# A change to a kernel

A Trainium2 kernel in Tile. Each change is traced through the code before it is run; then its result is given, and at the end why.

## The inputs

From the reference program:

~~~python
D_MODEL = 1024
BATCH = 1
SEQ = 1024
DEPTH = 1
DEC_BATCH = 1
DEC_SEQ = 64
PAST_LEN = 1024
CHUNK = 64
Q_BLOCK = 128
HEAD_DIM = 64
N_HEADS_A = 8
N_KV_A = 2
N_IDX_HEADS = 8
IDX_DIM = 64
TOPK_MAX = 256
N_HEADS_B = 8
MIX_WIDTH = (N_HEADS_A + N_HEADS_B) * HEAD_DIM
ROT_DIM = HEAD_DIM // 4
ROPE_THETA = 500000.0
D_FF = 2816
LN_EPS = 1e-5
ALPHA = (2.0 * DEPTH) ** 0.25
BETA = (8.0 * DEPTH) ** -0.25
COL_SIZES = (N_HEADS_A * HEAD_DIM, N_KV_A * HEAD_DIM, N_KV_A * HEAD_DIM,
             N_IDX_HEADS * IDX_DIM, IDX_DIM, N_IDX_HEADS,
             N_HEADS_B * HEAD_DIM, N_HEADS_B * HEAD_DIM, N_HEADS_B * HEAD_DIM, N_HEADS_B)
N_IN = sum(COL_SIZES)
kernel_name = "hybrid_dsa_fox_streaming_step"
_drawn_inputs = setup_inputs
def setup_inputs(seed: int = 0) -> dict:
    key = jax.random.key(seed)
    ks = jax.random.split(key, 24)
    f32 = jnp.float32
    nrm = lambda k, shape, scale: jax.random.normal(k, shape, f32) * scale
    cache_rows = (DEPTH, DEC_BATCH, PAST_LEN)
    return {
        "x_prompt": nrm(ks[0], (BATCH, SEQ, D_MODEL), 1.0),
        "x_sample": nrm(ks[1], (DEC_BATCH, DEC_SEQ, D_MODEL), 1.0),
        "cache_k_a": nrm(ks[2], cache_rows + (N_KV_A, HEAD_DIM), 1.0),
        "cache_v_a": nrm(ks[3], cache_rows + (N_KV_A, HEAD_DIM), 1.0),
        "cache_kidx_a": nrm(ks[4], cache_rows + (IDX_DIM,), 1.0),
        "cache_k_b": nrm(ks[5], cache_rows + (N_HEADS_B, HEAD_DIM), 1.0),
        "cache_v_b": nrm(ks[6], cache_rows + (N_HEADS_B, HEAD_DIM), 1.0),
        "cache_logf_b": jax.nn.log_sigmoid(jax.random.uniform(ks[7], cache_rows + (N_HEADS_B,), f32, 1.0, 5.0)
                                           + nrm(ks[8], cache_rows + (N_HEADS_B,), 1.0)),
        "w_in": nrm(ks[9], (DEPTH, D_MODEL, N_IN), D_MODEL ** -0.5),
        "b_f": jax.random.uniform(ks[10], (DEPTH, N_HEADS_B), f32, 1.0, 5.0),
        "w_out": nrm(ks[11], (DEPTH, MIX_WIDTH, D_MODEL), BETA * MIX_WIDTH ** -0.5),
        "ln1_g": 1.0 + nrm(ks[12], (DEPTH, D_MODEL), 0.05),
        "ln1_b": nrm(ks[13], (DEPTH, D_MODEL), 0.02),
        "ffn1_w_gate": nrm(ks[14], (DEPTH, D_MODEL, D_FF), D_MODEL ** -0.5),
        "ffn1_w_up": nrm(ks[15], (DEPTH, D_MODEL, D_FF), D_MODEL ** -0.5),
        "ffn1_w_down": nrm(ks[16], (DEPTH, D_FF, D_MODEL), BETA * D_FF ** -0.5),
        "ln2_g": 1.0 + nrm(ks[17], (DEPTH, D_MODEL), 0.05),
        "ln2_b": nrm(ks[18], (DEPTH, D_MODEL), 0.02),
        "ln3_g": 1.0 + nrm(ks[19], (DEPTH, D_MODEL), 0.05),
        "ln3_b": nrm(ks[20], (DEPTH, D_MODEL), 0.02),
        "ffn2_w_gate": nrm(ks[21], (DEPTH, D_MODEL, D_FF), D_MODEL ** -0.5),
        "ffn2_w_up": nrm(ks[22], (DEPTH, D_MODEL, D_FF), D_MODEL ** -0.5),
        "ffn2_w_down": nrm(ks[23], (DEPTH, D_FF, D_MODEL), BETA * D_FF ** -0.5),
    }
def setup_inputs(seed=0):
    import zlib
    import numpy as np
    out = dict(_drawn_inputs(seed))
    spreads = {}
    factors = {'cache_logf_b': 4.972, 'ln2_b': 2.862, 'ln3_b': 2.951}
    for name, (base, spread) in spreads.items():
        noise = np.random.default_rng([zlib.crc32(name.encode()), seed]).standard_normal(out[name].shape)
        drawn = base * np.exp(spread * noise) if base else spread * noise
        out[name] = __import__('jax').numpy.asarray(drawn.astype(out[name].dtype))
    for name, factor in factors.items():
        out[name] = (out[name] * factor).astype(out[name].dtype)
    return out
~~~

## The kernel

This version passes the check below. Parts that the changes do not touch are left out, as marked.

~~~python
from contextlib import ExitStack
import numpy as np
import concourse.bass as bass
import concourse.tile as tile
from concourse import mybir
from concourse._compat import with_exitstack
F32 = mybir.dt.float32
F32R = mybir.dt.float32r
F16 = mybir.dt.float16
I32 = mybir.dt.int32
AF = mybir.ActivationFunctionType
ALU = mybir.AluOpType
P = 128
D = 1024
KD = D // P
SEQ = 1024
DEC = 64
PAST = 1024
FF = 2816
NF = FF // P
NT = 9
GN = (384, 384, 320)
HD = 64
TOPK = 256
ALPHA = 2.0 ** 0.25
LN_EPS = 1e-5
NEG = -1.0e30
LOW = -3.0e38
BIG = 3.0e38
IDXW = 8.0 ** -0.5
C_QA, C_KA, C_VA, C_QI, C_KI, C_WI, C_QB, C_KB, C_VB, C_FB = (
    0, 512, 640, 768, 1280, 1344, 1352, 1864, 2376, 2888)
def rows_of(t):
    return P if t < 8 else DEC
@with_exitstack
def hybrid_step(ctx: ExitStack, tc: tile.TileContext, i, o):
    nc = tc.nc
    V, S, G, PE, DMA = nc.vector, nc.scalar, nc.gpsimd, nc.tensor, nc.sync
# ... lines 39 to 48 left out
    def w2(name):
        return i[name].rearrange("l a b -> (l a) b")
    cst = ctx.enter_context(tc.tile_pool(name="cst", bufs=1))
    xpool = ctx.enter_context(tc.tile_pool(name="xp", bufs=1))
    wp = ctx.enter_context(tc.tile_pool(name="wp", bufs=3))
    mp = ctx.enter_context(tc.tile_pool(name="mp", bufs=2))
    sp = ctx.enter_context(tc.tile_pool(name="sp", bufs=6))
    ps = ctx.enter_context(tc.tile_pool(name="ps", bufs=2, space=bass.MemoryType.PSUM))
    dp = ctx.enter_context(tc.tile_pool(name="dp", bufs=1, space=bass.MemoryType.DRAM))
    def big(name):
        return ps.tile([P, 1024], F32, tag="big", name=name, bufs=2)
    def sm(name):
        return ps.tile([P, 512], F32, tag="sm", name=name, bufs=4)
    ident = cst.tile([P, P], F32, name="ident")
    DMA.dma_start(ident, i["c_ident"])
    xh = [xpool.tile([P, KD, 384], F32R, name=f"xh{g}") for g in range(3)]
    xl = [xpool.tile([P, KD, 384 if g < 2 else 320], F32R, name=f"xl{g}") for g in range(3)]
    def f(ap):
        return ap.bitcast(F32)
    def split(hi, lo, src):
        S.copy(hi, src)
        V.tensor_tensor(lo, src, f(hi), ALU.subtract)
    def mm(out, lhsT, rhs, start, stop):
        PE.matmul(out, lhsT, rhs, start=start, stop=stop)
    def lhs(t, k):
        g, c = t // 3, (t % 3) * P
        hi = xh[g][:, k, c:c + P]
        return hi, (xl[g][:, k, c:c + P] if t < 8 else None)
    def to_xT(t, z):
        g, c, r = t // 3, (t % 3) * P, rows_of(t)
        for hf in range(2):
# ... lines 80 to 89 left out
    def wsplit(src, shape=None):
        st = wp.tile([P, 1024], F32, tag="st", name="wst")
        DMA.dma_start(st if shape is None else st.rearrange("p (a b) -> p a b", a=shape), src)
        wh = wp.tile([P, 1024], F32R, tag="wh", name="wh")
        wl = wp.tile([P, 1024], F32R, tag="wl", name="wl")
        split(wh, wl, st)
        return wh, wl
    def ffn_a(wg, wu, hT):
        for ff in range(NF):
# ... lines 99 to 115 left out
            for g in range(3):
                sg = mp.tile([P, 384], F32, tag="hsh", name="sg")
# ... lines 118 to 142 left out
    def h_split(hT):
        def get(g, k):
            n = GN[g]
            hh = mp.tile([P, 384], F32R, tag="hsh", name="hh")
            hl = mp.tile([P, 384], F32R, tag="hsl", name="hl")
            split(hh[:, :n], hl[:, :n], hT[g][:, k, :])
            if g == 2:
                G.tensor_copy(hh[:, 320:384], f(hl[:, 256:320]))
            return [(hh[:, j * P:(j + 1) * P], hl[:, j * P:(j + 1) * P] if 3 * g + j < 8 else None)
                    for j in range(3)]
        return get
    def layer_norm(t, z, acc, gt, bt):
        r = rows_of(t)
        for hf in range(2):
# ... lines 157 to 160 left out
        st = sp.tile([P, 2, 6], F32, tag="bst", name="bst")
        mv = sp.tile([P, 2], F32, tag="bmv", name="bmv")
        rs = sp.tile([P, 1], F32, tag="brs", name="brs")
        for hf in range(2):
            V.bn_stats(st[:r, hf, :], z[:r, hf * 512:(hf + 1) * 512])
        V.bn_aggr(mv[:r], st[:r])
        ve = sp.tile([P, 2], F32, tag="bve", name="bve")
# ... lines 168 to 176 left out
    def x_src(t):
        return x_p[t * P:(t + 1) * P, :] if t < 8 else x_s
    def load_gb(gt, bt, gn, bn):
        DMA.dma_start(gt, i[gn].to_broadcast([P, D]))
        DMA.dma_start(bt, i[bn].to_broadcast([P, D]))
    h1d = [dp.tile([P, D], F32, name=f"h1d{t}") for t in range(NT)]
    h2d = [dp.tile([P, D], F32, name=f"h2d{t}") for t in range(NT)]
    def ffn(wg, wu, wd, gn, bn, res, emit):
        with tc.tile_pool(name="hp", bufs=1) as hp:
            hT = [hp.tile([P, NF, GN[g]], F32, tag=f"hT{g}", name=f"hT{g}") for g in range(3)]
            ffn_a(wg, wu, hT)
            st = {}
            def pre(g):
                if g == 0:
                    zz = hp.tile([P, 8, D], F32, tag="hT0", name="zz")
                    st["zz"] = zz
                for j in range(3):
                    t = 3 * g + j
                    r = rows_of(t)
                    DMA.dma_start(st["zz"][:r, t % 6, :], res(t)[:r])
                if g == 0:
                    load_gb(st["zz"][:, 6, :], st["zz"][:, 7, :], gn, bn)
            def post(t, acc):
                z = st["zz"][:, t % 6, :]
                layer_norm(t, z, acc, st["zz"][:, 6, :], st["zz"][:, 7, :])
                emit(t, z)
            gemm_b(NF, h_split(hT), wd, pre, post)
    for t in range(NT):
        r = rows_of(t)
        xt = wp.tile([P, 1024], F32, tag="st", name="xt")
        DMA.dma_start(xt[:r], x_src(t))
        to_xT(t, xt)
    def emit1(t, z):
        r = rows_of(t)
        to_xT(t, z)
        DMA.dma_start(h1d[t][:r], z[:r])
    ffn(w2("ffn1_w_gate"), w2("ffn1_w_up"), w2("ffn1_w_down"), "ln1_g", "ln1_b", x_src, emit1)
    TT = SEQ + DEC
    qiT = [dp.tile([4, 2, P, P], F32, name=f"qiT{t}") for t in range(NT)]
    qaT = dp.tile([4, 2, P, TT], F32, name="qaT")
    qbT = dp.tile([4, 2, P, TT], F32, name="qbT")
    kaT = dp.tile([1, 2, P, TT], F32, name="kaT")
    kbT = dp.tile([4, 2, P, TT], F32, name="kbT")
    kacT = dp.tile([1, 2, P, PAST], F32, name="kacT")
    kbcT = dp.tile([4, 2, P, PAST], F32, name="kbcT")
    vaS = dp.tile([TT, 2, 2, HD], F32, name="vaS")
    vbS = dp.tile([TT, 8, 2, HD], F32, name="vbS")
    vacS = dp.tile([PAST, 2, 2, HD], F32, name="vacS")
    vbcS = dp.tile([PAST, 8, 2, HD], F32, name="vbcS")
    cumd_p = dp.tile([8, SEQ], F32, name="cumd_p")
    cumd_s = dp.tile([8, TT], F32, name="cumd_s")
    def oview(name, extra):
        return o[name].rearrange("l b s h d -> (l b s) (h d)" if extra else "l b s h -> (l b s) h")
    def out_rows(name_p, name_s, extra, t):
        if t < 8:
            return oview(name_p, extra)[t * P:(t + 1) * P, :]
        return oview(name_s, extra)
    OFF = {}
# ... lines 235 to 240 left out
    NSC = off
    ap_ = tc.tile_pool(name="att", bufs=1)
    att = ap_.__enter__()
    sc = att.tile([P, NSC], F32, name="sc")
    junk = att.tile([P, TT], F16, name="junk")
    csum = att.tile([P, TT], F16, name="csum")
    rope = att.tile([P, NT, 2, 8], F32, name="rope")
    DMA.dma_start(rope, i["c_rope"])
    caus = att.tile([P, P], F32, name="caus")
    DMA.dma_start(caus, i["c_causal"])
    causs = att.tile([P, DEC], F32, name="causs")
    DMA.dma_start(causs, i["c_causal_s"])
    chm = att.tile([P, 256], F32, name="chm")
    DMA.dma_start(chm, i["c_chunk"])
    fl = att.tile([P, NT, 32], F32, name="fl")
    G.memset(fl, 0.0)
    cq = att.tile([P, 8, 32], F32, name="cq")
    cqs = att.tile([P, 4], F32, name="cqs")
    bfb = att.tile([P, 8], F32, name="bfb")
    DMA.dma_start(bfb, i["b_f"].to_broadcast([P, 8]))
    pin_ = tc.tile_pool(name="pin", bufs=1)
    pin = pin_.__enter__()
    def rope_apply(t, ot, c0, nh):
        r = rows_of(t)
        v = ot[:r, c0:c0 + nh * HD].rearrange("p (h d) -> p h d", h=nh)
        x1, x2 = v[:, :, 0:8], v[:, :, 8:16]
        cosb = rope[:r, t, 0:1, :].to_broadcast([r, nh, 8])
        sinb = rope[:r, t, 1:2, :].to_broadcast([r, nh, 8])
        a = pin.tile([P, 4, 8], F32, tag="ra", name="ra", bufs=4)
        b = pin.tile([P, 4, 8], F32, tag="rb", name="rb", bufs=4)
        G.tensor_tensor(a[:r, :nh], x1, sinb, ALU.mult)
        G.tensor_tensor(b[:r, :nh], x2, sinb, ALU.mult)
        G.tensor_tensor(x1, x1, cosb, ALU.mult)
        G.tensor_tensor(x2, x2, cosb, ALU.mult)
        G.tensor_tensor(x1, x1, b[:r, :nh], ALU.subtract)
        G.tensor_tensor(x2, x2, a[:r, :nh], ALU.add)
    pend_h = []
    LAG = 2
    def flush(left=0):
        while len(pend_h) > 2 * left:
            pend_h.pop(0)()
    def load_w(c0, n, store, eng):
        def sp2(hi, lo, src):
            S.copy(hi, src)
            eng.tensor_tensor(lo, src, f(hi), ALU.subtract)
        if store == "w":
            us = []
            for u in range(2):
                st = wp.tile([P, 1024], F32, tag="st", name="wst")
                DMA.dma_start(st.rearrange("p (a b) -> p a b", a=4),
                              w_in[u * 512:(u + 1) * 512, c0:c0 + n].rearrange("(k p) c -> p k c", p=P))
                wh = wp.tile([P, 1024], F32R, tag="wh", name="wh")
                wl = wp.tile([P, 1024], F32R, tag="wl", name="wl")
                sp2(wh, wl, st)
                us.append((wh, wl))
            def wt(k):
                h, l = us[k // 4]
                s = slice((k % 4) * 256, (k % 4) * 256 + n)
                return h[:, s], l[:, s]
        else:
            iwh = pin.tile([P, KD, 328], F32R, tag="iwh", name="iwh")
            iwl = pin.tile([P, KD, 328], F32R, tag="iwl", name="iwl")
            for k0, kn in ((0, 3), (3, 3), (6, 2)):
                st = wp.tile([P, 1024], F32, tag="st", name="ist")
# ... lines 305 to 307 left out
            def wt(k):
                return iwh[:, k, :n], iwl[:, k, :n]
        return wt
    def in_proj(gi):
        c0, n, store, handle, hook = groups[gi][:5]
        if gi == 0:
            groups[0].append(load_w(c0, n, store, groups[0][5]))
        wt = groups[gi][6]
        for t in range(NT):
            r = rows_of(t)
            pt = sm(f"ip{c0}_{t}")
            for k in range(KD):
                hi, lo = lhs(t, k)
                a, b = wt(k)
                mm(pt[:, :n], hi, a, k == 0, False)
                mm(pt[:, :n], hi, b, False, lo is None and k == KD - 1)
                if lo is not None:
                    mm(pt[:, :n], lo, a, False, k == KD - 1)
            ot = pin.tile([P, 328], F32, tag="ot", name="ot", bufs=4)
            S.copy(ot[:r, :n], pt[:r, :n])
            if t == 8:
                o2 = pin.tile([P, 328], F32, tag="ot", name="o2", bufs=4)
                S.copy(o2[:r, :n], pt[64:128, :n])
                G.tensor_tensor(ot[:r, :n], o2[:r, :n], ot[:r, :n], ALU.add)
            if t == 2 and gi + 1 < len(groups):
                g2 = groups[gi + 1]
                g2.append(load_w(g2[0], g2[1], g2[2], g2[5]))
            flush(LAG)
            pend_h.append(lambda t=t, r=r, ot=ot: handle(t, r, ot))
            pend_h.append((lambda t=t: hook(t)) if hook is not None else (lambda: None))
    def tsplit(r, src, npair, scale, dst, c, cs, eng, name):
        pt = sm("ts" + name)
        for q in range(npair):
            PE.transpose(pt[:, q * r:(q + 1) * r], src[:r, c + q * P:c + (q + 1) * P], ident[:r, :r])
        w = npair * r
        hl = pin.tile([P, 2, 2, P], F32R, tag="hl", name="hl", bufs=2)
        hi, lo = hl[:, :npair, 0, :r], hl[:, :npair, 1, :r]
        pv = pt[:, :w].rearrange("p (a t) -> p a t", a=npair)
        S.activation(hi, pv, AF.Copy, scale=scale)
        if eng is V:
            V.scalar_tensor_tensor(lo, pv, scale, f(hi), ALU.mult, ALU.subtract)
        else:
            ft = pin.tile([P, 2, P], F32, tag="ft", name="ft", bufs=2)
            fv = ft[:, :npair, :r]
            S.activation(fv, pv, AF.Copy, scale=scale)
            G.tensor_tensor(lo, fv, f(hi), ALU.subtract)
        a0 = cs[0] // P
        DMA.dma_start(dst[a0:a0 + npair, :, :, cs[1]:cs[1] + r].rearrange("a s p t -> p (a s) t"),
                      f(hl[:, :npair, :, :r]).rearrange("p a s t -> p (a s) t"))
    def vsplit(r, src, nh, dst):
        vt = pin.tile([P, 4, 2, HD], F32R, tag="vt", name="vt", bufs=2)
        sv = src.rearrange("p (h d) -> p h d", h=nh)
        S.copy(vt[:r, :nh, 0, :], sv)
        G.tensor_tensor(vt[:r, :nh, 1, :], sv, f(vt[:r, :nh, 0, :]), ALU.subtract)
        DMA.dma_start(dst, f(vt[:r, :nh]))
    def h_qi(c):
        def h(t, r, ot):
            rope_apply(t, ot, 0, 4)
            tsplit(r, ot, 2, 1.0, qiT[t], 0, (c, 0), V, "qi")
        return h
    pidx_ = tc.tile_pool(name="pidx", bufs=1)
    pidx = pidx_.__enter__()
    kih = pidx.tile([P, TT], F32R, name="kih")
    kil = pidx.tile([P, TT], F32R, name="kil")
    kch = pidx.tile([P, PAST], F32R, name="kch")
    kcl = pidx.tile([P, PAST], F32R, name="kcl")
    wi_all = pidx.tile([P, NT, 8], F32, name="wi_all")
    def kdup(hi, lo, src):
        for c in (0, 64):
            S.copy(hi[c:c + 64], src)
            V.tensor_tensor(lo[c:c + 64], src, f(hi[c:c + 64]), ALU.subtract)
    def cached_kidx():
        kcd = pidx.tile([P, 8, HD], F32, tag="qs", name="kcd", bufs=2)
        DMA.dma_start(kcd, ck_i.rearrange("(a p) d -> p a d", p=P))
        for hf in range(2):
            pt = sm(f"kc{hf}")
            for q in range(4):
                PE.transpose(pt[:64, q * P:(q + 1) * P], kcd[:, 4 * hf + q, :], ident)
            cs = slice(hf * 512, (hf + 1) * 512)
            kdup(kch[:, cs], kcl[:, cs], pt[:64, :])
    def idx_scores(t):
        if t < 2:
            return
        r = rows_of(t)
        n = P * (t + 1)
        qs = pidx.tile([P, 8, P], F32R, tag="qs", name="qsi", bufs=2)
        for s in range(2):
            for c in ((0,) if t < 8 else (0, 64)):
                for hh in range(2):
                    DMA.dma_start(f(qs[64 * s:64 * s + 64, hh::2, c:c + r]),
                                  qiT[t][:, s, 64 * hh:64 * hh + 64, 0:r].rearrange("a d t -> d a t"))
        if t < 8:
            pieces = [(0, n, kih, kil, 0)]
        else:
            pieces = [(0, 1024, kch, kcl, 0), (1024, 64, kih, kil, 1024)]
        for d0, nn, kh_, kl_, s0 in pieces:
            dst = sc[:, OFF[t] + d0:OFF[t] + d0 + nn]
            for h in range(8):
                pq = big(f"iq{t}_{h}") if nn > 64 else sm(f"iq{t}_{h}_{d0}")
                for c in range(0, nn, 512):
                    w = min(512, nn - c)
                    mm(pq[:, c:c + w], qs[:, h, :], kh_[:, s0 + c:s0 + c + w], True, False)
                    mm(pq[:, c:c + w], qs[:, h, :], kl_[:, s0 + c:s0 + c + w], False, True)
                rt = wp.tile([P, 1024], F32, tag="st", name="rt")
                S.activation(rt[:, :nn], pq[:, :nn], AF.Relu)
                if h == 0:
                    V.tensor_scalar(dst, rt[:, :nn], wi_all[:, t, 0:1], None, ALU.mult)
                else:
                    V.scalar_tensor_tensor(dst, rt[:, :nn], wi_all[:, t, h:h + 1], dst, ALU.mult, ALU.add)
        if t < 8:
            G.memset(sc[0:64, OFF[t] + n - 64:OFF[t] + n], LOW)
    def h_ki(t, r, ot):
        rope_apply(t, ot, 0, 4)
        rope_apply(t, ot, 256, 1)
        DMA.dma_start(out_rows("new_kidx_p", "new_kidx_s", False, t), ot[:r, 256:320])
        tsplit(r, ot, 2, 1.0, qiT[t], 0, (256, 0), V, "qi")
        pk = sm(f"pk{t}")
        PE.transpose(pk[:64, :r], ot[:r, 256:320], ident[:r, :r])
        ks = slice(t * P, t * P + r)
        kdup(kih[:, ks], kil[:, ks], pk[:64, :r])
        for c in ((0,) if t < 8 else (0, 64)):
            V.tensor_scalar(wi_all[c:c + r, t, :], ot[:r, 320:328], IDXW, 0.125, ALU.mult, ALU.mult)
    entries = [(OFF[b], P * (b + 1)) for b in range(2, 8)] + [(OFF[8], TT)]
    NE = len(entries)
    def topk():
        cnt = att.tile([P, 8], F32, tag="cnt", name="cnt", bufs=1)
        ge = att.tile([P, 8], I32, tag="ge", name="ge", bufs=1)
        cur = att.tile([P, 8], I32, tag="cur", name="cur", bufs=1)
        cand = att.tile([P, 8], I32, tag="cand", name="cand", bufs=1)
        sgn = att.tile([P, 8], I32, tag="sgn", name="sgn", bufs=1)
        V.memset(cand, 0)
        V.memset(cur, 0)
        V.memset(cnt, 0.0)
        def count(op):
            for e, (of, n) in enumerate(entries):
                V.tensor_scalar(junk[:, :n], sc[:, of:of + n], cand[:, e:e + 1].bitcast(F32), None, op, ALU.add,
                                accum_out=cnt[:, e:e + 1])
        count(ALU.is_ge)
        V.tensor_scalar(sgn, cnt, float(TOPK), -1.0, ALU.is_lt, ALU.mult)
        V.tensor_scalar(cand, sgn, 1 << 30, None, ALU.bitwise_xor)
        for b in range(30, -1, -1):
            count(ALU.is_ge)
            V.tensor_scalar(ge, cnt, float(TOPK), None, ALU.is_ge)
            V.scalar_tensor_tensor(cur, ge, b, cur, ALU.logical_shift_left, ALU.bitwise_or)
            if b > 0:
                V.scalar_tensor_tensor(cand, cur, 1 << (b - 1), sgn, ALU.bitwise_or, ALU.bitwise_xor)
            else:
                V.tensor_tensor(cand, cur, sgn, ALU.bitwise_xor)
        count(ALU.is_gt)
        V.tensor_scalar(cnt, cnt, -1.0, float(TOPK), ALU.mult, ALU.add)
        for e, (of, n) in enumerate(entries):
            s = sc[:, of:of + n]
            th = cand[:, e:e + 1].bitcast(F32)
            V.tensor_scalar(junk[:, :n], s, th, None, ALU.is_equal)
            V.tensor_tensor_scan(csum[:, :n], junk[:, :n], junk[:, :n], 0.0, ALU.add, ALU.max)
            V.scalar_tensor_tensor(junk[:, :n], csum[:, :n], cnt[:, e:e + 1], junk[:, :n], ALU.is_le, ALU.mult)
            V.scalar_tensor_tensor(s, s, th, junk[:, :n], ALU.is_gt, ALU.add)
            V.tensor_scalar(s, s, -NEG, NEG, ALU.mult, ALU.add)
    def put(name, t, zc, ap):
        DMA.dma_start(out_rows(name + "_p", name + "_s", True, t)[:, zc:zc + ap.shape[1]], ap)
    def rows(d, t, h0, nh):
        return d[t * P:t * P + rows_of(t), h0:h0 + nh]
    def h_kb(half):
        def h(t, r, ot):
            put("new_k_b", t, half * 256, ot[:r, 0:256])
            tsplit(r, ot, 2, 1.0, kbT, 0, (half * 256, t * P), G, "kb")
        return h
    def h_qb(half):
        def h(t, r, ot):
            tsplit(r, ot, 2, 0.125, qbT, 0, (half * 256, t * P), G, "qb")
        return h
    def h_vb(half):
        def h(t, r, ot):
            put("new_v_b", t, half * 256, ot[:r, 0:256])
            vsplit(r, ot[:r, 0:256], 4, rows(vbS, t, 4 * half, 4))
            if half:
                G.tensor_tensor(fl[:r, t, 0:8], ot[:r, 256:264], bfb[:r], ALU.add)
        return h
    def h_qa(half):
        def h(t, r, ot):
            rope_apply(t, ot, 0, 4)
            tsplit(r, ot, 2, 0.125, qaT, 0, (half * 256, t * P), G, "qa")
        return h
    def h_kva(t, r, ot):
        rope_apply(t, ot, 0, 2)
        put("new_k_a", t, 0, ot[:r, 0:128])
        put("new_v_a", t, 0, ot[:r, 128:256])
        tsplit(r, ot, 1, 1.0, kaT, 0, (0, t * P), G, "ka")
        vsplit(r, ot[:r, 128:256], 2, rows(vaS, t, 0, 2))
    cached = {}
    def cached_load(a):
        rs_ = slice(a * P, (a + 1) * P)
        ck = pc.tile([P, 512], F32, tag="clk", name="clk")
        DMA.dma_start(ck.rearrange("p (h d) -> p h d", h=8), ck_b[rs_])
        cv = pc.tile([P, 512], F32, tag="clv", name="clv")
        DMA.dma_start(cv.rearrange("p (h d) -> p h d", h=8), cv_b[rs_])
        ca = pc.tile([P, 256], F32, tag="cla", name="cla")
        DMA.dma_start(ca[:, 0:128].rearrange("p (h d) -> p h d", h=2), ck_a[rs_])
        DMA.dma_start(ca[:, 128:256].rearrange("p (h d) -> p h d", h=2), cv_a[rs_])
        cached[a] = (ck, cv, ca)
    def cached_kv(t):
        if t < 8:
            cached_load(t)
        if t >= 1:
            a = t - 1
            rs_ = slice(a * P, (a + 1) * P)
            ck, cv, ca = cached.pop(a)
            for hf in range(2):
                tsplit(P, ck, 2, 1.0, kbcT, hf * 256, (hf * 256, a * P), G, "kbc")
                vsplit(P, cv[:, hf * 256:hf * 256 + 256], 4, vbcS[rs_, 4 * hf:4 * hf + 4])
            tsplit(P, ca, 1, 1.0, kacT, 0, (0, a * P), G, "kac")
            vsplit(P, ca[:, 128:256], 2, vacS[rs_])
    def log_sigmoid_cum():
        mul, add = ALU.mult, ALU.add
        a = plf.tile([P, NT, 8], F32, tag="ls_a", name="ls_a", bufs=1)
        e = plf.tile([P, NT, 8], F32, tag="ls_e", name="ls_e", bufs=1)
        q = plf.tile([P, NT, 8], F32, tag="ls_q", name="ls_q", bufs=1)
        x = fl[:, :, 0:8]
        V.scalar_tensor_tensor(a, x, -1.0, x, mul, ALU.max)
        S.activation(e, a, AF.Exp, scale=-1.0)
        V.tensor_scalar(q, e, 2.0, None, add)
        V.reciprocal(q, q)
        V.tensor_tensor(e, e, q, mul)
        V.tensor_tensor(q, e, e, mul)
        V.tensor_scalar(a, q, 1.0 / 17, 1.0 / 15, mul, add)
        for c in (13, 11, 9, 7, 5, 3):
            V.tensor_tensor(a, a, q, mul)
            V.tensor_scalar(a, a, 1.0 / c, None, add)
        V.tensor_tensor(a, a, q, mul)
        V.tensor_tensor(a, a, e, mul)
        V.tensor_tensor(a, a, e, add)
        V.tensor_scalar(x, x, 0.0, None, ALU.min)
        V.scalar_tensor_tensor(x, a, -2.0, x, mul, add)
        for t in range(NT):
            DMA.dma_start(out_rows("new_logf_p", "new_logf_s", False, t), fl[:rows_of(t), t, 0:8])
        cf = plf.tile([P, 8, 32], F32, name="cf")
        G.memset(cf, 0.0)
        DMA.dma_start(cf[:, :, 0:8], clf.rearrange("(a p) h -> p a h", p=P))
        lt = plf.tile([32, TT], F32, name="lt")
        cm = plf.tile([32, TT], F32, name="cm")
        for kind in range(2):
            src = fl if kind == 0 else cf
            for hf in range(2):
                pt = sm(f"lf{kind}_{hf}")
                for q4 in range(4):
                    PE.transpose(pt[:32, q4 * P:(q4 + 1) * P], src[:, 4 * hf + q4, :], ident)
                V.tensor_copy(lt[:, hf * 512:(hf + 1) * 512], pt[:32, :])
            n = SEQ
            if kind == 1:
                pt = sm("lf_n")
                PE.transpose(pt[:32, :DEC], fl[:DEC, 8, :], ident[:DEC, :DEC])
                V.tensor_copy(lt[:, SEQ:TT], pt[:32, :DEC])
                n = TT
            V.tensor_tensor_scan(cm[:, :n], lt[:, :n], lt[:, :n], 0.0, ALU.add, ALU.bypass)
            DMA.dma_start((cumd_p if kind == 0 else cumd_s), cm[:8, :n])
            if kind == 0:
                for hf in range(2):
                    pt = sm(f"cq{hf}")
                    for q4 in range(4):
                        b = 4 * hf + q4
                        PE.transpose(pt[:, q4 * 32:(q4 + 1) * 32], cm[:, b * P:(b + 1) * P], ident[:32, :32])
                    V.tensor_copy(cq[:, 4 * hf:4 * hf + 4, :].rearrange("p a b -> p (a b)"), pt[:, :128])
        for hh in range(2):
            for j in range(4):
                DMA.dma_start(cqs[64 * hh:64 * hh + 64, j:j + 1],
                              cumd_s[2 * j + hh:2 * j + hh + 1, SEQ:TT].rearrange("a b -> b a"))
    groups = [
        [C_QI, 256, "w", h_qi(0), None, V],
        [C_QI + 256, 328, "p", h_ki, None, V],
        [C_KB, 256, "w", h_kb(0), lambda t: idx_scores(t) if t < 5 else None, V],
        [C_VB + 256, 264, "p", h_vb(1), lambda t: idx_scores(5 + t // 2) if t % 2 == 0 and t < 8 else None, V],
        [C_VB, 256, "w", h_vb(0), None, G],
        [C_QB, 256, "p", h_qb(0), None, G],
        [C_KB + 256, 256, "w", h_kb(1), None, G],
        [C_QB + 256, 256, "p", h_qb(1), cached_kv, G],
        [C_QA, 256, "w", h_qa(0), None, G],
        [C_QA + 256, 256, "p", h_qa(1), None, G],
# ... lines 585 to 589 left out
        in_proj(gi)
    flush()
    pidx_.__exit__(None, None, None)
    plf_ = tc.tile_pool(name="plf", bufs=1)
    plf = plf_.__enter__()
    log_sigmoid_cum()
    plf_.__exit__(None, None, None)
    pc_ = tc.tile_pool(name="pc", bufs=3)
    pc = pc_.__enter__()
    for gi in range(5, 11):
        in_proj(gi)
    flush()
    pc_.__exit__(None, None, None)
    pin_.__exit__(None, None, None)
    pf_ = tc.tile_pool(name="pf", bufs=2)
    pf = pf_.__enter__()
    def trow(tT, s, row):
        return tT[row // P, s, row % P:row % P + HD, :]
    def make_k(tT, row, cT):
        kh = pf.tile([P, TT], F32R, tag="kh", name="kh")
        kl = pf.tile([P, TT], F32R, tag="kl", name="kl")
        for s, k in ((0, kh), (1, kl)):
            for c in (0, 64):
                if cT is None:
                    DMA.dma_start(f(k[c:c + 64, 0:SEQ]), trow(tT, s, row)[:, 0:SEQ])
                else:
                    DMA.dma_start(f(k[c:c + 64, 0:PAST]), trow(cT, s, row))
                    DMA.dma_start(f(k[c:c + 64, PAST:TT]), trow(tT, s, row)[:, SEQ:TT])
        return kh, kl
    def make_q(tT, row):
        qs = pf.tile([P, SEQ], F32R, tag="qs", name="qs")
        for s in range(2):
            DMA.dma_start(f(qs[64 * s:64 * s + 64, :]), trow(tT, s, row)[:, 0:SEQ])
        return qs
    def make_v(vS, h, vc):
        vs = pf.tile([P, NT, 2, HD], F32R, tag="vs", name="vs")
        DMA.dma_start(f(vs[:, 0:8]), (vS[0:SEQ] if vc is None else vc)[:, h].rearrange("(a p) s d -> p a s d", p=P))
        if vc is not None:
            DMA.dma_start(f(vs[:DEC, 8]), vS[SEQ:TT, h])
        return vs
    def vst(vs, kt):
        r = rows_of(kt)
        return vs[:r, kt, :, :].rearrange("p a b -> p (a b)")
    def softmax_tail(e, n, mx):
        su = sp.tile([P, 1], F32, tag="su", name="su")
        S.activation(e[:, :n], e[:, :n], AF.Exp, bias=mx, scale=-1.0, accum_out=su)
        V.reciprocal(su, su)
        G.tensor_scalar(e[:, :n], e[:, :n], su, 1.0, ALU.mult, ALU.mult)
    ecnt = [0]
    def e_tile():
        ecnt[0] += 1
        m = ecnt[0] % 9
        if m < 3:
            return pf.tile([P, 1024], F32, tag="e", name="e", bufs=3)
        return wp.tile([P, 1024], F32, tag="st" if m % 2 else "wh", name="e")
    def attn_soft(ht, qp, ops, bias):
        kh, kl, qs = ops["kh"], ops["kl"], ops["qs"]
        es = []
        for b in (2 * qp, 2 * qp + 1):
            n = P * (b + 1)
            pq = big(f"pq{ht}_{b}")
            for c in range(0, n, 512):
                w = min(512, n - c)
                mm(pq[:, c:c + w], qs[:, b * P:(b + 1) * P], kh[:, c:c + w], True, False)
                mm(pq[:, c:c + w], qs[:, b * P:(b + 1) * P], kl[:, c:c + w], False, True)
            e = e_tile()
            mx = sp.tile([P, 1], F32, tag="mx", name="mx")
            bi = bias(b, n, e)
            V.tensor_tensor_reduce(e[:, :n], pq[:, :n], bi, -1.0, BIG, ALU.add, ALU.min, mx)
            softmax_tail(e, n, mx)
            es.append(e)
        return es
    def attn_pv(ht, qp, ops, es):
        vs = ops["vs"]
        kx, pb = ht // 2, 64 * (ht % 2)
        acc = sm(f"acc{ht}_{qp}")
        b0, b1 = 2 * qp, 2 * qp + 1
        for k2 in range(0, b1 + 1, 2):
            last = k2 == b0
            pt = sm(f"pt{ht}_{qp}_{k2}")
            lst = [(es[0], k2), (es[1], k2)] + ([] if last else [(es[0], k2 + 1)]) + [(es[1], k2 + 1)]
            for m, (e, kt) in enumerate(lst):
                PE.transpose(pt[:, m * P:(m + 1) * P], e[:, kt * P:(kt + 1) * P], ident)
            w = len(lst) * P
            pp = wp.tile([P, 1024], F32R, tag="wl", name="pp")
# ... lines 675 to 682 left out
        tm = mp.tile([P, 384], F32, tag="hsh", name="tm")
# ... lines 684 to 692 left out
    def sample_soft(kx, kvs, q_src, bias):
        shared = kvs[0] is kvs[1]
        tT, row = q_src
        qs = pf.tile([P, 2, P], F32R, tag="qss", name="qss")
# ... lines 697 to 702 left out
        pq = big(f"sq{kx}")
# ... lines 704 to 710 left out
        e = pf.tile([P, TT], F32, tag="es", name="es", bufs=1)
        mx = sp.tile([P, 2], F32, tag="mx2", name="mx2")
# ... lines 713 to 718 left out
    def sample_pv(kx, kvs, e):
# ... lines 720 to 722 left out
        for k4 in range(0, NT, 4):
# ... lines 724 to 729 left out
            pp = wp.tile([P, 1024], F32R, tag="wl", name="spp")
            split(pp[:r, :w], pp[:r, 512:512 + w], pt[:r, :w])
            pps.append(pp)
        for h in ((0,) if shared else (0, 1)):
            n0, n1 = (0, 128) if shared else (64 * h, 64 * h + 64)
            for kt in range(NT):
                r, m, pp = rows_of(kt), kt % 4, pps[kt // 4]
                for hl in range(2):
                    mm(acc[:, n0:n1], vst(kvs[h][2], kt), pp[:r, hl * 512 + m * P + n0:hl * 512 + m * P + n1],
                       kt == 0 and hl == 0, kt == NT - 1 and hl == 1)
        tm = mp.tile([P, 384], F32, tag="hsh", name="stm")
        for h in range(2):
            pr = slice(64 * h, 64 * h + 64)
            S.copy(tm[pr, 0:64], acc[64:128, 64 * h:64 * h + 64])
            V.tensor_tensor(tm[pr, 0:64], acc[0:64, 64 * h:64 * h + 64], tm[pr, 0:64], ALU.add)
        split(xh[2][:, kx, 256:320], xl[2][:, kx, 256:320], tm[:, 0:64])
        G.tensor_copy(xh[2][:, kx, 320:384], f(xl[2][:, kx, 256:320]))
    def bias_b(h, cb):
        def bias(b, n, e):
            G.tensor_scalar(e[:, :n], cb[:, :n], -1.0, cq[:, b, h:h + 1], ALU.mult, ALU.add)
            G.tensor_tensor(e[:, n - P:n], e[:, n - P:n], caus, ALU.add)
            return e[:, :n]
        return bias
    def bias_a(b, n, e):
        if b >= 2:
            return sc[:, OFF[b]:OFF[b] + n]
        return chm[:, 256 - n:256]
    def prep_b(h):
        def prep(ops):
            ops["kh"], ops["kl"] = make_k(kbT, h * HD, None)
            ops["qs"] = make_q(qbT, h * HD)
            ops["vs"] = make_v(vbS, h, None)
            cb = pf.tile([P, TT], F32, tag="cb", name="cb")
            DMA.dma_start(cb[:, :SEQ], cumd_p[h:h + 1, :].to_broadcast([P, SEQ]))
            ops["bias"] = bias_b(h, cb)
        return prep
    kva = {}
    def prep_a(h):
        def prep(ops):
            kv = h // 4
            if h % 4 == 0:
                kva[kv] = make_k(kaT, kv * HD, None) + (make_v(vaS, kv, None),)
            ops["kh"], ops["kl"], ops["vs"] = kva[kv]
            ops["qs"] = make_q(qaT, h * HD)
            ops["bias"] = bias_a
        return prep
    def prep_bs(j):
        def prep(ops):
            kvs = []
            cb = pf.tile([P, TT], F32, tag="cb", name="cbs")
            for hh in range(2):
                h = 2 * j + hh
                kvs.append(make_k(kbT, h * HD, kbcT) + (make_v(vbS, h, vbcS),))
                DMA.dma_start(cb[64 * hh:64 * hh + 64, :], cumd_s[h:h + 1, :].to_broadcast([64, TT]))
            ops["kvs"] = kvs
            def bias(e):
                G.tensor_scalar(e, cb, -1.0, cqs[:, j:j + 1], ALU.mult, ALU.add)
                G.tensor_tensor(e[:, SEQ:TT], e[:, SEQ:TT], causs, ALU.add)
                return e
            ops["bias"] = bias
        return prep
    def prep_as(kv):
        def prep(ops):
            one = make_k(kaT, kv * HD, kacT) + (make_v(vaS, kv, vacS),)
            ops["kvs"] = (one, one)
            ops["bias"] = lambda e: sc[:, OFF[8]:OFF[8] + TT]
        return prep
    def u_prompt(ht, qp, ops):
        return (lambda: attn_soft(ht, qp, ops, ops["bias"]), lambda es: attn_pv(ht, qp, ops, es))
    def u_sample(kx, src, ops):
        return (lambda: sample_soft(kx, ops["kvs"], src, ops["bias"]), lambda e: sample_pv(kx, ops["kvs"], e))
    jobs = []
    for j in range(4):
# ... lines 803 to 805 left out
        ops = {}
        jobs.append((prep_bs(j), ops, [u_sample(4 + j, (qbT, 2 * j * HD), ops)]))
    for kv in range(2):
        for h in range(4 * kv, 4 * kv + 4):
            ops = {}
            jobs.append((prep_a(h), ops, [u_prompt(h, qp, ops) for qp in range(4)]))
        ops = {}
        jobs.append((prep_as(kv), ops, [u_sample(j, (qaT, 2 * j * HD), ops)
                                        for j in (2 * kv, 2 * kv + 1)]))
    AHEAD = 2
    NB_JOBS = 12
    flat = [(jn, un) for jn, (_, _, units) in enumerate(jobs) for un in range(len(units))]
    prepped = 0
    pend = []
    for fi, (jn, un) in enumerate(flat):
        look = flat[min(len(flat) - 1, fi + 2)][0]
        while prepped <= max(look, jn):
            jobs[prepped][0](jobs[prepped][1])
            prepped += 1
        if jn == NB_JOBS and un == 0:
            topk()
        soft, pv = jobs[jn][2][un]
        pend.append((pv, soft()))
        if len(pend) > AHEAD:
            p, es = pend.pop(0)
            p(es)
    for p, es in pend:
        p(es)
    pf_.__exit__(None, None, None)
    ap_.__exit__(None, None, None)
    with tc.tile_pool(name="pl", bufs=1) as pl:
        gt = pl.tile([P, D], F32, name="gt")
        bt = pl.tile([P, D], F32, name="bt")
        load_gb(gt, bt, "ln2_g", "ln2_b")
        zt = pl.tile([P, NT, D], F32, name="zt")
        def pre(g):
            for t in range(3 * g, 3 * g + 3):
                r = rows_of(t)
                DMA.dma_start(zt[:r, t, :], h1d[t][:r])
        def post(t, acc):
            z = zt[:, t, :]
            layer_norm(t, z, acc, gt, bt)
            to_xT(t, z)
            r = rows_of(t)
            DMA.dma_start(h2d[t][:r], z[:r])
# ... lines 851 to 853 left out
    def emit2(t, z):
        r = rows_of(t)
        DMA.dma_start(yp[t * P:(t + 1) * P, :] if t < 8 else ys, z[:r])
    ffn(w2("ffn2_w_gate"), w2("ffn2_w_up"), w2("ffn2_w_down"), "ln3_g", "ln3_b", lambda t: h2d[t], emit2)
_INS = ['x_prompt', 'x_sample', 'cache_k_a', 'cache_v_a', 'cache_kidx_a', 'cache_k_b', 'cache_v_b', 'cache_logf_b',
        'w_in', 'b_f', 'w_out', 'ln1_g', 'ln1_b', 'ffn1_w_gate', 'ffn1_w_up', 'ffn1_w_down',
        'ln2_g', 'ln2_b', 'ln3_g', 'ln3_b', 'ffn2_w_gate', 'ffn2_w_up', 'ffn2_w_down']
_OUTS = [('y_prompt', (1, 1024, 1024)), ('y_sample', (1, 64, 1024)),
# ... lines 862 to 873 left out
    causal = np.where(a[None, :] <= a[:, None], 0.0, NEG).astype(f32)
# ... lines 875 to 884 left out
def kernel(**inputs):
# ... lines 886 to 892 left out
    for name, a in arrays.items():
        i[name] = nc.dram_tensor(name, a.shape, mybir.dt.from_np(a.dtype), kind="ExternalInput").ap()
    for name, shape in _OUTS:
        o[name] = nc.dram_tensor(name, shape, F32, kind="ExternalOutput").ap()
# ... lines 897 to 901 left out
~~~

## The check

Each version is built for the chip and then run in the instruction-level simulator with its race detector on. The run must end, and the outputs must be finite and agree with the reference within bounds. A version can fail by a data race, a semaphore race, a deadlock, NaN or inf, wrong values, a read of memory that it has not written, or a refusal by the build. The simulator fills memory that was never written with NaN and refuses most reads of bytes that still belong to an earlier tile. Tile gives a tile its slot at its first write; tiles of one tag take their slots in the order in which the code first writes them, while other ready work may be reordered; a deadlock over slots is found when the kernel is built. The race detector takes semaphore waits and drains, with what follows from them, as order. Queue order serves between TensorE's matmuls and transposes, except in the row-tile case below; on another engine it does not order a compute instruction's write after an earlier compute instruction's read, whatever the distance. It also counts as data races, when nothing orders them, two engines on one PSUM bank and 32-partition quadrant, reads included; two matmuls from different row tiles of one tiling mode into one bank and quadrant; and two Pool instructions in which different Q7 cores both read or both write the same 16 partitions, the cores being counted from each operand's start partition. A wait on an engine's compute instruction covers its earlier compute instructions. Most reads of SBUF or PSUM bytes last written under another tensor's name are refused, padding included.

## Change 1, to the kernel above

~~~diff
--- before.py
+++ after.py
@@ -248,6 +248,10 @@
     DMA.dma_start(rope, i["c_rope"])
     caus = att.tile([P, P], F32, name="caus")
     DMA.dma_start(caus, i["c_causal"])
+    identr = att.tile([P, P], F32R, name="identr")
+    V.tensor_copy(identr, ident)
+    causr = att.tile([P, P], F32R, name="causr")
+    V.tensor_copy(causr, caus)
     causs = att.tile([P, DEC], F32, name="causs")
     DMA.dma_start(causs, i["c_causal_s"])
     chm = att.tile([P, 256], F32, name="chm")
@@ -276,6 +280,9 @@
         G.tensor_tensor(x2, x2, a[:r, :nh], ALU.add)
     pend_h = []
     LAG = 2
+    N1 = 20
+    hp_ = [pin]
+    hb = [2, 2]
     def flush(left=0):
         while len(pend_h) > 2 * left:
             pend_h.pop(0)()
@@ -340,14 +347,14 @@
         for q in range(npair):
             PE.transpose(pt[:, q * r:(q + 1) * r], src[:r, c + q * P:c + (q + 1) * P], ident[:r, :r])
         w = npair * r
-        hl = pin.tile([P, 2, 2, P], F32R, tag="hl", name="hl", bufs=2)
+        hl = hp_[0].tile([P, 2, 2, P], F32R, tag="hl", name="hl", bufs=hb[0])
         hi, lo = hl[:, :npair, 0, :r], hl[:, :npair, 1, :r]
         pv = pt[:, :w].rearrange("p (a t) -> p a t", a=npair)
         S.activation(hi, pv, AF.Copy, scale=scale)
         if eng is V:
             V.scalar_tensor_tensor(lo, pv, scale, f(hi), ALU.mult, ALU.subtract)
         else:
-            ft = pin.tile([P, 2, P], F32, tag="ft", name="ft", bufs=2)
+            ft = hp_[0].tile([P, 2, P], F32, tag="ft", name="ft", bufs=hb[1])
             fv = ft[:, :npair, :r]
             S.activation(fv, pv, AF.Copy, scale=scale)
             G.tensor_tensor(lo, fv, f(hi), ALU.subtract)
@@ -355,7 +362,7 @@
         DMA.dma_start(dst[a0:a0 + npair, :, :, cs[1]:cs[1] + r].rearrange("a s p t -> p (a s) t"),
                       f(hl[:, :npair, :, :r]).rearrange("p a s t -> p (a s) t"))
     def vsplit(r, src, nh, dst):
-        vt = pin.tile([P, 4, 2, HD], F32R, tag="vt", name="vt", bufs=2)
+        vt = hp_[0].tile([P, 4, 2, HD], F32R, tag="vt", name="vt", bufs=hb[1])
         sv = src.rearrange("p (h d) -> p h d", h=nh)
         S.copy(vt[:r, :nh, 0, :], sv)
         G.tensor_tensor(vt[:r, :nh, 1, :], sv, f(vt[:r, :nh, 0, :]), ALU.subtract)
@@ -429,32 +436,70 @@
             V.tensor_scalar(wi_all[c:c + r, t, :], ot[:r, 320:328], IDXW, 0.125, ALU.mult, ALU.mult)
     entries = [(OFF[b], P * (b + 1)) for b in range(2, 8)] + [(OFF[8], TT)]
     NE = len(entries)
+    on_act = (5, 6)
     def topk():
-        cnt = att.tile([P, 8], F32, tag="cnt", name="cnt", bufs=1)
-        ge = att.tile([P, 8], I32, tag="ge", name="ge", bufs=1)
-        cur = att.tile([P, 8], I32, tag="cur", name="cur", bufs=1)
-        cand = att.tile([P, 8], I32, tag="cand", name="cand", bufs=1)
-        sgn = att.tile([P, 8], I32, tag="sgn", name="sgn", bufs=1)
+        def st(name, dt):
+            return att.tile([P, 8], dt, tag=name, name=name, bufs=1)
+        cnt, kth, neg = st("cnt", F32), st("kth", F32), st("neg", F32)
+        ge, cur, cand, sgn, low, t16 = (st(n, I32) for n in ("ge", "cur", "cand", "sgn", "low", "t16"))
         V.memset(cand, 0)
         V.memset(cur, 0)
         V.memset(cnt, 0.0)
-        def count(op):
-            for e, (of, n) in enumerate(entries):
+        V.memset(kth, float(TOPK))
+        for e in on_act:
+            V.memset(kth[:, e:e + 1], float(2 * TOPK - 1 - entries[e][1]))
+        def count(op, es):
+            for e in es:
+                of, n = entries[e]
                 V.tensor_scalar(junk[:, :n], sc[:, of:of + n], cand[:, e:e + 1].bitcast(F32), None, op, ALU.add,
                                 accum_out=cnt[:, e:e + 1])
-        count(ALU.is_ge)
+        def count_act():
+            V.tensor_scalar(neg[:, a0:a1], cand[:, a0:a1].bitcast(F32), -1.0, None, ALU.mult)
+            for e in on_act:
+                of, n = entries[e]
+                S.activation(csum[:, :n], sc[:, of:of + n], AF.Sign, bias=neg[:, e:e + 1], scale=1.0,
+                             accum_out=cnt[:, e:e + 1])
+        a0, a1 = (min(on_act), max(on_act) + 1) if on_act else (0, 0)
+        every = range(NE)
+        by_dve = [e for e in every if e not in on_act]
+        count(ALU.is_ge, every)
         V.tensor_scalar(sgn, cnt, float(TOPK), -1.0, ALU.is_lt, ALU.mult)
         V.tensor_scalar(cand, sgn, 1 << 30, None, ALU.bitwise_xor)
+        yield
         for b in range(30, -1, -1):
-            count(ALU.is_ge)
-            V.tensor_scalar(ge, cnt, float(TOPK), None, ALU.is_ge)
+            if on_act:
+                count_act()
+            count(ALU.is_ge, by_dve)
+            V.tensor_tensor(ge, cnt, kth, ALU.is_ge)
             V.scalar_tensor_tensor(cur, ge, b, cur, ALU.logical_shift_left, ALU.bitwise_or)
             if b > 0:
                 V.scalar_tensor_tensor(cand, cur, 1 << (b - 1), sgn, ALU.bitwise_or, ALU.bitwise_xor)
-            else:
-                V.tensor_tensor(cand, cur, sgn, ALU.bitwise_xor)
-        count(ALU.is_gt)
+            yield
+        if on_act:
+            V.tensor_scalar(low, cur, 0xFFFF, None, ALU.bitwise_and)
+            V.tensor_scalar(low, low, 1.0, None, ALU.add)
+            V.tensor_scalar(t16, low, 16, None, ALU.logical_shift_right)
+            V.tensor_scalar(low, low, 0xFFFF, None, ALU.bitwise_and)
+            V.tensor_scalar(cand, cur, 16, None, ALU.logical_shift_right)
+            V.tensor_tensor(cand, cand, t16, ALU.add)
+            V.scalar_tensor_tensor(low, cand, 16, low, ALU.logical_shift_left, ALU.bitwise_or)
+            V.tensor_tensor(cand, low, sgn, ALU.bitwise_xor)
+            count(ALU.is_ge, on_act)
+            for e in on_act:
+                V.memset(kth[:, e:e + 1], float(TOPK))
+            V.tensor_tensor(ge, cnt, kth, ALU.is_ge)
+            for e in on_act:
+                c = slice(e, e + 1)
+                V.copy_predicated(cur[:, c], ge[:, c], low[:, c])
+            yield
+        V.tensor_tensor(cand, cur, sgn, ALU.bitwise_xor)
+        V.tensor_scalar(t16, cand, 0x7F800000, None, ALU.bitwise_and)
+        V.tensor_scalar(kth, t16.bitcast(F32), 0.0, None, ALU.is_gt)
+        cf_ = cand[:, :NE].bitcast(F32)
+        V.tensor_tensor(cf_, cf_, kth[:, :NE], ALU.mult)
+        count(ALU.is_gt, every)
         V.tensor_scalar(cnt, cnt, -1.0, float(TOPK), ALU.mult, ALU.add)
+        yield
         for e, (of, n) in enumerate(entries):
             s = sc[:, of:of + n]
             th = cand[:, e:e + 1].bitcast(F32)
@@ -462,7 +507,8 @@
             V.tensor_tensor_scan(csum[:, :n], junk[:, :n], junk[:, :n], 0.0, ALU.add, ALU.max)
             V.scalar_tensor_tensor(junk[:, :n], csum[:, :n], cnt[:, e:e + 1], junk[:, :n], ALU.is_le, ALU.mult)
             V.scalar_tensor_tensor(s, s, th, junk[:, :n], ALU.is_gt, ALU.add)
-            V.tensor_scalar(s, s, -NEG, NEG, ALU.mult, ALU.add)
+            G.tensor_scalar(s, s, -NEG, NEG, ALU.mult, ALU.add)
+            yield
     def put(name, t, zc, ap):
         DMA.dma_start(out_rows(name + "_p", name + "_s", True, t)[:, zc:zc + ap.shape[1]], ap)
     def rows(d, t, h0, nh):
@@ -540,33 +586,34 @@
         V.scalar_tensor_tensor(x, a, -2.0, x, mul, add)
         for t in range(NT):
             DMA.dma_start(out_rows("new_logf_p", "new_logf_s", False, t), fl[:rows_of(t), t, 0:8])
-        cf = plf.tile([P, 8, 32], F32, name="cf")
+        cf = plf.tile([P, 8, 32], F32, name="cf", bufs=1)
         G.memset(cf, 0.0)
         DMA.dma_start(cf[:, :, 0:8], clf.rearrange("(a p) h -> p a h", p=P))
-        lt = plf.tile([32, TT], F32, name="lt")
-        cm = plf.tile([32, TT], F32, name="cm")
+        last = plf.tile([32, 2], F32, name="last", bufs=1)
+        V.memset(last, 0.0)
+        yield
         for kind in range(2):
             src = fl if kind == 0 else cf
-            for hf in range(2):
-                pt = sm(f"lf{kind}_{hf}")
-                for q4 in range(4):
-                    PE.transpose(pt[:32, q4 * P:(q4 + 1) * P], src[:, 4 * hf + q4, :], ident)
-                V.tensor_copy(lt[:, hf * 512:(hf + 1) * 512], pt[:32, :])
-            n = SEQ
-            if kind == 1:
-                pt = sm("lf_n")
-                PE.transpose(pt[:32, :DEC], fl[:DEC, 8, :], ident[:DEC, :DEC])
-                V.tensor_copy(lt[:, SEQ:TT], pt[:32, :DEC])
-                n = TT
-            V.tensor_tensor_scan(cm[:, :n], lt[:, :n], lt[:, :n], 0.0, ALU.add, ALU.bypass)
-            DMA.dma_start((cumd_p if kind == 0 else cumd_s), cm[:8, :n])
-            if kind == 0:
-                for hf in range(2):
-                    pt = sm(f"cq{hf}")
-                    for q4 in range(4):
-                        b = 4 * hf + q4
-                        PE.transpose(pt[:, q4 * 32:(q4 + 1) * 32], cm[:, b * P:(b + 1) * P], ident[:32, :32])
-                    V.tensor_copy(cq[:, 4 * hf:4 * hf + 4, :].rearrange("p a b -> p (a b)"), pt[:, :128])
+            for c in range(4 if kind == 0 else 5):
+                pt = sm(f"lf{kind}_{c}")
+                n = 256 if c < 4 else DEC
+                if c < 4:
+                    for q in range(2):
+                        PE.transpose(pt[:32, q * P:(q + 1) * P], src[:, 2 * c + q, :], ident)
+                else:
+                    PE.transpose(pt[:32, :DEC], fl[:DEC, 8, :], ident[:DEC, :DEC])
+                lt = mp.tile([32, 384], F32, tag="hsl", name="lt")
+                cm = mp.tile([32, 384], F32, tag="hsl", name="cm")
+                V.tensor_copy(lt[:, :n], pt[:32, :n])
+                V.tensor_tensor_scan(cm[:, :n], lt[:, :n], lt[:, :n], last[:, kind:kind + 1], ALU.add, ALU.bypass)
+                V.tensor_copy(last[:, kind:kind + 1], cm[:, n - 1:n])
+                DMA.dma_start((cumd_p if kind == 0 else cumd_s)[:, c * 256:c * 256 + n], cm[:8, :n])
+                yield
+                if kind == 0:
+                    pt = sm(f"cq{c}")
+                    for q in range(2):
+                        PE.transpose(pt[:, q * 32:(q + 1) * 32], cm[:, q * P:(q + 1) * P], ident[:32, :32])
+                    V.tensor_copy(cq[:, 2 * c:2 * c + 2, :].rearrange("p a b -> p (a b)"), pt[:, :64])
         for hh in range(2):
             for j in range(4):
                 DMA.dma_start(cqs[64 * hh:64 * hh + 64, j:j + 1],
@@ -577,8 +624,8 @@
         [C_KB, 256, "w", h_kb(0), lambda t: idx_scores(t) if t < 5 else None, V],
         [C_VB + 256, 264, "p", h_vb(1), lambda t: idx_scores(5 + t // 2) if t % 2 == 0 and t < 8 else None, V],
         [C_VB, 256, "w", h_vb(0), None, G],
-        [C_QB, 256, "p", h_qb(0), None, G],
-        [C_KB + 256, 256, "w", h_kb(1), None, G],
+        [C_QB, 256, "p", h_qb(0), lambda t: next(lsg, None), G],
+        [C_KB + 256, 256, "w", h_kb(1), lambda t: next(lsg, None), G],
         [C_QB + 256, 256, "p", h_qb(1), cached_kv, G],
         [C_QA, 256, "w", h_qa(0), None, G],
         [C_QA + 256, 256, "p", h_qa(1), None, G],
@@ -590,12 +637,17 @@
         in_proj(gi)
     flush()
     pidx_.__exit__(None, None, None)
-    plf_ = tc.tile_pool(name="plf", bufs=1)
-    plf = plf_.__enter__()
-    log_sigmoid_cum()
-    plf_.__exit__(None, None, None)
-    pc_ = tc.tile_pool(name="pc", bufs=3)
+    pc_ = tc.tile_pool(name="pc", bufs=2)
     pc = pc_.__enter__()
+    plf = pc
+    hp_[0] = pc
+    hb[0] = 3
+    hb[1] = 2
+    lsg = log_sigmoid_cum()
+    next(lsg)
+    tk = topk()
+    for _ in range(N1):
+        next(tk)
     for gi in range(5, 11):
         in_proj(gi)
     flush()
@@ -630,10 +682,11 @@
     def vst(vs, kt):
         r = rows_of(kt)
         return vs[:r, kt, :, :].rearrange("p a b -> p (a b)")
+    last_act, last_dve = [], []
     def softmax_tail(e, n, mx):
         su = sp.tile([P, 1], F32, tag="su", name="su")
-        S.activation(e[:, :n], e[:, :n], AF.Exp, bias=mx, scale=-1.0, accum_out=su)
-        V.reciprocal(su, su)
+        last_act[:] = [S.activation(e[:, :n], e[:, :n], AF.Exp, bias=mx, scale=-1.0, accum_out=su).ins]
+        last_dve[:] = [V.reciprocal(su, su).ins]
         G.tensor_scalar(e[:, :n], e[:, :n], su, 1.0, ALU.mult, ALU.mult)
     ecnt = [0]
     def e_tile():
@@ -651,7 +704,10 @@
             for c in range(0, n, 512):
                 w = min(512, n - c)
                 mm(pq[:, c:c + w], qs[:, b * P:(b + 1) * P], kh[:, c:c + w], True, False)
-                mm(pq[:, c:c + w], qs[:, b * P:(b + 1) * P], kl[:, c:c + w], False, True)
+                diag = ops["causal"] and c + w == n
+                mm(pq[:, c:c + w], qs[:, b * P:(b + 1) * P], kl[:, c:c + w], False, not diag)
+                if diag:
+                    mm(pq[:, n - P:n], identr, causr, False, True)
             e = e_tile()
             mx = sp.tile([P, 1], F32, tag="mx", name="mx")
             bi = bias(b, n, e)
@@ -747,7 +803,6 @@
     def bias_b(h, cb):
         def bias(b, n, e):
             G.tensor_scalar(e[:, :n], cb[:, :n], -1.0, cq[:, b, h:h + 1], ALU.mult, ALU.add)
-            G.tensor_tensor(e[:, n - P:n], e[:, n - P:n], caus, ALU.add)
             return e[:, :n]
         return bias
     def bias_a(b, n, e):
@@ -762,6 +817,7 @@
             cb = pf.tile([P, TT], F32, tag="cb", name="cb")
             DMA.dma_start(cb[:, :SEQ], cumd_p[h:h + 1, :].to_broadcast([P, SEQ]))
             ops["bias"] = bias_b(h, cb)
+            ops["causal"] = True
         return prep
     kva = {}
     def prep_a(h):
@@ -772,6 +828,7 @@
             ops["kh"], ops["kl"], ops["vs"] = kva[kv]
             ops["qs"] = make_q(qaT, h * HD)
             ops["bias"] = bias_a
+            ops["causal"] = False
         return prep
     def prep_bs(j):
         def prep(ops):
@@ -814,6 +871,8 @@
                                         for j in (2 * kv, 2 * kv + 1)]))
     AHEAD = 2
     NB_JOBS = 12
+    PER = 0.8
+    steps = 0.0
     flat = [(jn, un) for jn, (_, _, units) in enumerate(jobs) for un in range(len(units))]
     prepped = 0
     pend = []
@@ -823,9 +882,15 @@
             jobs[prepped][0](jobs[prepped][1])
             prepped += 1
         if jn == NB_JOBS and un == 0:
-            topk()
+            for _ in tk:
+                pass
         soft, pv = jobs[jn][2][un]
         pend.append((pv, soft()))
+        steps += PER
+        while steps >= 1.0:
+            steps -= 1.0
+            with tc.issue_after(last_dve[0]), tc.issue_after(last_act[0]):
+                next(tk, None)
         if len(pend) > AHEAD:
             p, es = pend.pop(0)
             p(es)
~~~

### Trace

1. Hunks in order.
- `identr`, `causr`: two [128,128] F32R tiles in `att`, written by VectorE.
- `hp_`, `hb`: pool indirection for `hl`, `ft`, `vt`.
- `tsplit`/`vsplit`: those tags come from `hp_[0]`.
- `topk`: now a generator; entries 5 and 6 counted on ScalarE by Sign into `csum`/`cnt`; new `kth`, `neg`, `low`, `t16`; the last mask op moves to Pool.
- `log_sigmoid_cum`: a generator; chunked scans, `last` carries, `lt`/`cm` in `mp` tag `hsl`.
- `groups` 5 and 6: hooks step `lsg`.
- Pools: `plf` gone, `pc` has 2 bufs, 20 topk steps run early.
- `softmax_tail`: records two instructions.
- `attn_soft`: a third matmul adds the causal mask; `bias_b` loses its Pool add; `causal` flags.
- Unit loop: `tk` stepped under `issue_after`.

2. Space. In the `pidx` phase `att` grows by 2*512 plus 4*32 = 1152 B. Is there room? `att`: `sc` 5312*4 = 21248, `junk`+`csum` 4352, `rope` 576, `caus` 512, `causs` 256, `chm` 1024, `fl` 1152, `cq` 1024, `cqs`+`bfb` 64, five small tiles 160, giving 30368; new 31520. `pin`: `ra`+`rb` 1024, `iwh`+`iwl` 20992, `ot` 5248, `hl` 4096, `ft` 2048, `vt` 4096 = 37504. `pidx`: 8704+8192+288+8192 = 25376. Sum over the base pools: 94400. The feed-forward phase puts `hT` over the same base: 22*(384+384+320)*4 = 95744, and that fits. So 94400 fits too.

3. `pc` phase: `clk` 4096, `clv` 4096, `cla` 2048, `hl` 3*2048, `ft` 2048, `vt` 4096, `ls_*` 864, `cf` 1024, `last` 32 = 24448, below `pidx`'s 25376. The `pf` phase: `kh`,`kl` 17408, `qs` 8192, `vs` 9216, `e` 12288, `qss` 2048, `es` 4352, `cb` 8704 = 62208; with 31520 it is 93728, also below 95744.

4. `pc` slots. Does `clk` with two buffers jam? At hook t, `cached_load(t)` writes while a=t-1 is still live: two tiles. At t+1 the load needs the slot of t-1, whose readers were emitted at hook t. There is no cycle. `hp_[0] = pc` is set after `flush()`, so no queued handler straddles the two pools.

5. `lsg` count. `next(lsg)` consumes the first yield. Kind 0 gives 4, kind 1 gives 5; the tail with the `cqs` DMAs runs on the tenth further step. Two groups of nine tiles give 18 steps. The `lsg` and `plf` names are assigned before the hooks run. `cqs`, `cumd_p` and `cumd_s` are thus complete before `prep_b`/`prep_bs` are emitted.

6. Chunks. c=0: two transposes write `pt[:32, 0:256]`, copied to `lt[:, :256]`; the scan starts from `last[:, 0:1]`, memset to 0; `last` then takes `cm[:, 255:256]`. c=2 begins at row 512 with the carried sum. Kind 1, c=4: 64 columns to 1024:1088. `cq[:, 2c:2c+2, :]` is 64 columns from two 32-column transposes; c=3 fills blocks 6 and 7. All 32 rows of `cm` read by the transpose were written.

7. `hsl` has two slots: `lt` takes one, `cm` the other, in turn. Does the `cm` read after the yield block the next `cm`? Its transposes are emitted before the next `lt`, at the same step, and wait on the scan. No other printed line uses `hsl` during these groups. The slots keep turning.

8. Causal matmul. For b=5, n=768: c=512, w=256, `c + w == n`, so `diag`; the third matmul adds into columns 640:768. Are their written bits set? The start matmul of that bank covered 512:768, so it accumulates. As the Trainium skill's PSUM page states, the last-matmul flag does nothing on hardware, so ending the group over 128 of 256 columns loses no data. identity.T @ causr is `causr`; -1e30 times 0 is zero, and -1e30 survives F32R rounding as a huge negative. Earlier the same mask entered through `e`. After negation and exp the masked weight is 0. Bank b=1: n=256, columns 128:256, same result.

9. The removed Pool add carried no wait another line needs: `e` is still written by Pool over `[:n]` before VectorE reads it. `causal` is set in both prompt preps, and only `u_prompt` calls `attn_soft`.

10. Sign counting. The sum is #gt - #lt = 2#gt + #eq - n. Threshold 511-n: with #eq=0 it means #ge>=256 (512-n passes, 510-n fails). With #eq=1, sum = 2#ge-1-n, so 511-n is exactly 256. With ties of two or more, the value v may fail, but v minus one ulp has #eq=0 and passes, so `cur` ends one low. The correction tests `cur+1` by exact VectorE count and takes it through `copy_predicated`. The carry: `cur & 0xFFFF`, +1 (below 2^24, exact), carry in `t16`, high half added, recombined. Correct for 0xFFFF as well.

11. Can a candidate become NaN or inf in the Sign path? Every row has at least 320 visible scores of moderate size. Positive search: 2.0, then 2^65 or 2^-63 scale; an all-ones exponent is never reached. Negative search starts at about -2, then magnitude 3.7e19 only if needed. `LOW` minus these stays finite. `neg[:, 5:7]` is written before it is used as bias. `csum` in F16 holds only -1, 0, 1. The accumulator output overwrites, as `su` in `softmax_tail` needs, since `su` has no memset.

12. Column 7 is unused: `cnt`=0, so `sgn`=-1 and `cur`=0; at the end `cand`=0xFFFFFFFF. `cf_` takes `:NE`, seven columns, so NaN is not multiplied. But `V.tensor_scalar(kth, t16.bitcast(F32), 0.0, None, ALU.is_gt)` reads all eight, and `t16[:, 7]` is 0x7F800000, inf. The output is 1.0, finite, and column 7 of `kth` is never read again. Only an input check on inf would object; no printed line shows one. The bit operations carry raw patterns. This remains a small open risk.

13. The flush step: a subnormal threshold becomes 0, a normal one is multiplied by 1.0. With zeros tied at the threshold this gives the exact value again, so `is_gt` and `is_equal` work on 0.

14. Steps: 20 early yields cover the sign step and b=30..12. Left: 12 bits, correction, greater-than, 7 masks = 21. `NB_JOBS` is unchanged, and the `for _ in tk` drain precedes the first sparse head regardless, so `bias_a` reads finished `sc`. Scores for t=5..8 were emitted by group 3's hooks, before `tk` starts.

15. `issue_after`: `soft()` runs first. For a prompt unit `softmax_tail` fills both lists; lines 803-805 and part of `sample_soft` are left out, but any value is an earlier instruction. All edges point backward, and `tk` holds no rotating slot, so no cycle forms. ScalarE and VectorE write different `cnt` columns; `ge` reads both under generated waits.

16. Pool `G.tensor_scalar(s, s, ...)` is SBUF in place from partition 0, so its cores keep their own partitions. 1*1e30-1e30 gives 0, and 0 gives -1e30.

17. Weighing: no certain fault appears. The riskiest new access is the inf read of `t16` column 7, closed by its finite output and by `[:, :NE]` on the product; next is the Sign count, closed by the exact correction. A pass is forecast.

Verdict before the run: it passes the check (chance of passing: 77 in 100).

### Result

The version produced NaN or inf.

~~~text
NonfiniteError: t16_8633 has 128 nonfinite elements, 12.5%
~~~

## Trying a fix

Step 12 found this and left it open. The message's `t16` has 128 nonfinite elements, 12.5 per cent of 128 by 8: one per partition, the unused column 7, holding 0x7F800000. The float read must stop at `NE`, as the product already does.

~~~diff
--- before.py
+++ after.py
@@ -495,5 +495,5 @@
         V.tensor_tensor(cand, cur, sgn, ALU.bitwise_xor)
         V.tensor_scalar(t16, cand, 0x7F800000, None, ALU.bitwise_and)
-        V.tensor_scalar(kth, t16.bitcast(F32), 0.0, None, ALU.is_gt)
+        V.tensor_scalar(kth[:, :NE], t16[:, :NE].bitcast(F32), 0.0, None, ALU.is_gt)
         cf_ = cand[:, :NE].bitcast(F32)
         V.tensor_tensor(cf_, cf_, kth[:, :NE], ALU.mult)
~~~

Only columns 0 to 6 of `t16` are now read as floats, and their thresholds are finite. Column 7 of `kth` keeps its old 256 and is not read again. The other float views of `cand` stay within `a0:a1`, single entries or `:NE`. No space or count changes. What remains is a fault the stop hid, in the final masks, the interleaving or the causal matmul; the trace holds there, so a pass is likely. Chance of passing: 82 in 100.

The patched version passed the check.

The run confirms that bounding the read to `:NE` removes the stop and that no second fault hid behind it in the simulator; the patched version was not run on a chip. The patch only quiets the check: the inf pattern is no longer taken as a float, and every value that reaches an output is the same as before it. It adds no wait and gives up no overlap and no part of the change. The code shows no second place that needs the same bound.

## Why change 1 failed

The deciding rule comes from the check and the message: a nonfinite value that a VectorE instruction reads as a float fails the run, even where its result is unused. Before the change no line viewed the unused column as fp32: `topk` used `cand` as floats only in single entries below `NE`, and its operations over all eight columns took integers or finite counts.

Only the checker objects: `kth[:, 7]` is not read afterwards, since the product takes `kth[:, :NE]` and `cf_` has seven columns, so whatever the comparison yields there cannot reach an output.

The trace in hindsight. Step 12 was the place. It derived the right bits and named the reading line, then let it go with "Only an input check on inf would object; no printed line shows one." The stated check contradicts that: it lists NaN or inf as a failure in its own right, beside the demand that the outputs be finite. An inf operand is already on the way, and a finite result does not undo it.

Step 17 repeated the error by calling the read "closed by its finite output". The `:NE` bound on the product protects only the later read. Step 12's own arithmetic holds on every schedule, so it was a certain failure rather than "a small open risk". The patched version keeps every other line of the change.

To carry over. When a change masks integer bits and reinterprets them as floats over a whole tile, work out the value in the unused columns too. Under this check an inf that a VectorE instruction reads as a float fails the run even if its result is finite and never used.
